# A change to a kernel

A Trainium2 kernel in Tile for eight cores. Each change is traced through the code before it is run; then its result is given, and at the end why.

## The inputs

From the reference program:

~~~python
D_MODEL = 2048
BATCH = 1
SEQ = 128
DEPTH = 2
DEC_BATCH = 1
DEC_SEQ = 512
PAST_LEN = 128
GRID_W = 64
N_HEADS = 16
N_KV_HEADS = 4
HEAD_DIM = 128
GROUP = N_HEADS // N_KV_HEADS
BRANCH = N_HEADS * HEAD_DIM
KV_W = N_KV_HEADS * HEAD_DIM
PROJ_W = 2 * BRANCH + 2 * KV_W
N_MIXERS = 2
N_WINDOW_LAYERS = (DEPTH + 1) // 2
WINDOW = 128
Q_BLOCK = 128
ROPE_THETA = 10000.0
EPS = 1e-6
NEG_INF = -1e30
kernel_name = "hybrid_dit_prefix_window_axial_gqa_step"
_drawn_inputs = setup_float32
def setup_float32(seed: int = 0) -> dict:
    key = jax.random.key(0)
    ks = jax.random.split(key, 14)
    f32 = jnp.float32
    cache_shape = (DEC_BATCH, DEPTH, PAST_LEN, N_KV_HEADS, HEAD_DIM)
    return {
        "x_prompt": jax.random.normal(ks[0], (BATCH, SEQ, D_MODEL), f32),
        "x_sample": jax.random.normal(ks[1], (DEC_BATCH, DEC_SEQ, D_MODEL), f32),
        "c": jax.random.normal(ks[2], (DEC_BATCH, D_MODEL), f32),
        "cache_k": jax.random.normal(ks[3], cache_shape, f32),
        "cache_v": jax.random.normal(ks[4], cache_shape, f32),
        "c_ctx": jax.random.normal(ks[5], (D_MODEL,), f32),
        "norm_g": 1.0 + 0.02 * jax.random.normal(ks[6], (DEPTH, D_MODEL), f32),
        "w_mod": 0.5 * D_MODEL ** -0.5 * jax.random.normal(ks[7], (DEPTH, D_MODEL, 3 * D_MODEL), f32),
        "b_mod": 0.02 * jax.random.normal(ks[8], (DEPTH, 3 * D_MODEL), f32),
        "w_in": D_MODEL ** -0.5 * jax.random.normal(ks[9], (DEPTH, D_MODEL, PROJ_W), f32),
        "q_norm_g": 1.0 + 0.02 * jax.random.normal(ks[10], (DEPTH, HEAD_DIM), f32),
        "k_norm_g": 1.0 + 0.02 * jax.random.normal(ks[11], (DEPTH, HEAD_DIM), f32),
        "sinks": jax.random.normal(ks[12], (N_WINDOW_LAYERS, N_HEADS), f32),
        "w_out": BRANCH ** -0.5 * jax.random.normal(ks[13], (DEPTH, BRANCH, D_MODEL), f32),
    }
def setup_float32(seed=0):
    import zlib
    import numpy as np
    out = dict(_drawn_inputs(seed))
    spreads = {}
    factors = {'cache_k': 5.351,
     'cache_v': 4.281,
     'norm_g': 2.9,
     'q_norm_g': 8.0,
     'k_norm_g': 2.82,
     'sinks': 8.0}
    for name, (base, spread) in spreads.items():
        noise = np.random.default_rng([zlib.crc32(name.encode()), seed]).standard_normal(out[name].shape)
        drawn = base * np.exp(spread * noise) if base else spread * noise
        out[name] = __import__('jax').numpy.asarray(drawn.astype(out[name].dtype))
    for name, factor in factors.items():
        out[name] = (out[name] * factor).astype(out[name].dtype)
    return out
def setup_inputs():
    return {k: jnp.asarray(v).astype(jnp.bfloat16) for k, v in setup_float32(0).items()}
~~~

## The kernel

This version passes the check below. Lines that stand in the diff are not repeated here, as marked.

~~~python
import math
import numpy as np
import ml_dtypes
from concourse import mybir
import concourse.bass as bass
AF = mybir.ActivationFunctionType
ALU = mybir.AluOpType
AX = mybir.AxisListType
BF = mybir.dt.bfloat16
F32 = mybir.dt.float32
HF = mybir.dt.float16
P = 128
NC8 = 8
KT = 16
NCH = 5
EPS = 1e-6
NEG = -1e30
def input_shard_spec():
    r8 = ("core_a", "core_b", "hbm")
    r4 = ("core_a", "core_b")
    return {
        "x_prompt": (None, None, r8),
        "x_sample": (None, None, r8),
        "norm_g": (None, r8),
        "sinks": (None, r8),
        "cache_k": (None, None, None, r4, None),
        "cache_v": (None, None, None, r4, None),
        "w_out": (None, None, r8),
    }
def _consts():
    row = np.repeat(np.arange(8), 64).astype(np.float32)
    col = np.tile(np.arange(64), 8).astype(np.float32)
    inv = (np.float32(10000.0) ** (-np.arange(32, dtype=np.float32) / np.float32(32))).astype(np.float32)
    ang = np.stack([row[:, None] * inv, col[:, None] * inv], axis=1)
    cos, sin = np.cos(ang), np.sin(ang)
    t = np.stack([cos, sin, -sin], axis=0)
    t = t.reshape(3, 4, P, 64).transpose(2, 0, 1, 3).reshape(P, 3 * 4 * 64)
    i = np.arange(P)
    ident = np.eye(P, dtype=np.float32)
    prev = np.where(i[None, :] >= i[:, None], 0.0, NEG)
    nxt = np.where(i[None, :] <= i[:, None], 0.0, NEG)
    m = np.concatenate([ident, prev, nxt], axis=1)
    return np.ascontiguousarray(t.astype(np.float32)), np.ascontiguousarray(m.astype(ml_dtypes.bfloat16))
def kernel(tc, ins, outs):
    nc = tc.nc
    pid = nc.sync.partition_id()
    cs_np, m_np = _consts()
    cs_d = nc.inline_tensor(cs_np, name="rope_tab")
    m_d = nc.inline_tensor(m_np, name="mask_tab")
    def after(ins_, *deps):
        for d in deps:
            tc.add_manual_dep(
                ins_.ins, d.ins.name,
                mybir.DependencyInfo(mybir.DependencyClass.Sync, mybir.DependencyReason.DATA),
                reason="load pacing",
            )
    with (
        tc.sbuf_pool(name="const", bufs=1) as cp,
        tc.sbuf_pool(name="wt", bufs=1) as wp,
        tc.sbuf_pool(name="xch", bufs=1) as xp,
        tc.sbuf_pool(name="act", bufs=1) as ap_,
        tc.sbuf_pool(name="wk", bufs=2) as wk,
        tc.psum_pool(name="ps", bufs=1) as pp,
    ):
        h_all = [xp.tile([P, NC8, 2 * P], HF, name=f"hT_{c}") for c in range(NCH)]
        y_all = [xp.tile([P, NC8, 2 * P], HF, name=f"yT_{c}") for c in range(NCH)]
        hT = [h_all, h_all]
        yT = [y_all, y_all]
        ssq0_all = xp.tile([NC8, NCH * P], F32, name="ssq0_all")
        ssq1_all = [xp.tile([NC8, P], F32, name=f"ssq1_all{c}") for c in range(NCH)]
# ... lines 71 to 83 stand in the diff
            rows = cp.tile([48, P], BF, name="rows")
            nc.sync.dma_start(out=rows[0:16, :], in_=ins["c"][0].rearrange("(k p) -> k p", p=P))
            nc.sync.dma_start(out=rows[16:32, :], in_=ins["c_ctx"].rearrange("(k p) -> k p", p=P))
            nc.sync.dma_start(out=rows[32:36, :], in_=ins["norm_g"].rearrange("l (h p) -> (l h) p", p=P))
            for l in range(2):
                nc.sync.dma_start(
                    out=rows[36 + 6 * l : 42 + 6 * l, :],
                    in_=ins["b_mod"][l].rearrange("(w r) -> w r", w=3)[:, bass.ds(pid * 256, 256)].rearrange(
# ... lines 92 to 117 stand in the diff
                ds = []
                if "z" in what and l not in wz:
                    wz[l] = wp.tile([P, KT, 256], BF, name="wz")
                if "q" in what:
                    ds.append(nc.sync.dma_start(out=wq[l][:, r, 0:256], in_=src[:, r, bass.ds(pid * 256, 256)]))
                if "k" in what:
                    ds.append(nc.sync.dma_start(out=wq[l][:, r, 256:384], in_=src[:, r, bass.ds((pid // 2) * 128 + 4096, 128)]))
                    ds.append(nc.sync.dma_start(out=wq[l][:, r, 384:512], in_=src[:, r, bass.ds((pid // 2) * 128 + 4608, 128)]))
                if "z" in what:
                    ds.append(nc.sync.dma_start(out=wz[l][:, r, :], in_=src[:, r, bass.ds(pid * 256 + 2048, 256)]))
                for d in ds:
                    after(d, *deps)
            def load_wo(l, deps=()):
                src = ins["w_out"][l].rearrange("(k p) c -> p k c", p=P)
                wo[l] = wp.tile([P, KT, 256], BF, name="wo")
# ... lines 133 to 139 stand in the diff
            kctx = cp.tile([P, 2, P], BF, name="kctx")
            vctx = cp.tile([P, 2, P], BF, name="vctx")
            for k in range(0, KT, 4):
                load_win(0, k, 4, what="qk")
            nc.sync.dma_start(out=cst[:], in_=cs_d[:, :].rearrange("p (a b c) -> p a b c", a=3, b=4))
            for l in range(2):
                nc.sync.dma_start(out=gb[l][:, 0, :], in_=ins["q_norm_g"][l : l + 1, :].broadcast_to([P, P]))
                nc.sync.dma_start(out=gb[l][:, 1, :], in_=ins["k_norm_g"][l : l + 1, :].broadcast_to([P, P]))
            nc.sync.dma_start(out=snk[:], in_=ins["sinks"][0:1, :].broadcast_to([P, 2]))
# ... lines 149 to 156 stand in the diff
            nc.vector.memset(eps2[:, 1:2], 128.0 * EPS)
            nc.vector.memset(eps2[:, 2:3], 1.0)
            idh = cp.tile([P, P], HF, name="idh")
            nc.vector.tensor_copy(idh[:], ident)
            ones_b = cp.tile([P, P], BF, name="ones_b")
            nc.vector.memset(ones_b[:], 1.0)
            ones_f = cp.tile([NC8, P], F32, name="ones_f")
            nc.vector.memset(ones_f[:], 1.0)
            def ps(tag="pj", dt=HF):
                if tag == "pj":
                    return pp.tile([P, 512], F32, name="pj", bufs=2)
                if tag == "S":
                    return pp.tile([P, 1024], F32, name="S", bufs=2)
                if tag == "pt":
                    return pp.tile([P, 1024], dt, name="pt", bufs=1)
                if tag == "o":
                    return pp.tile([P, 512], F32, name="o", bufs=1)
            pt = ps("pt", BF)
            nc.tensor.transpose(pt[:, 0:48], rows[:], ident[0:48, 0:48])
            vec = cp.tile([P, 48], F32, name="vec")
            nc.vector.tensor_copy(vec[:], pt[:, 0:48])
            th_c = cp.tile([P, 32], F32, name="th_c")
            nc.vector.tensor_scalar(th_c[:], vec[:, 0:32], -80.0, None, op0=ALU.max)
            nc.scalar.activation(th_c[:], th_c[:], AF.Exp, scale=-1.0)
            nc.scalar.activation(th_c[:], th_c[:], AF.Ln, bias=eps2[:, 2:3])
            nc.scalar.activation(th_c[:], th_c[:], AF.Exp, scale=-1.0)
            sc = cp.tile([P, KT, 2], HF, name="sc")
            nc.vector.tensor_tensor(
                sc[:].rearrange("p k s -> p s k"), th_c[:].rearrange("p (s k) -> p s k", s=2),
                vec[:, 0:32].rearrange("p (s k) -> p s k", s=2), op=ALU.mult
            )
            x0T = ap_.tile([P, 2, NCH * P], BF, name="x0T")
            for g in range(0, 10, 5):
                pt = ps("pt", BF)
                for j in range(5):
                    nc.tensor.transpose(pt[:, j * P : (j + 1) * P], xtok[:, j, (g // 5) * P : (g // 5 + 1) * P], ident)
                nc.vector.tensor_copy(x0T[:, g // 5, :], pt[:, 0 : 5 * P])
            sq0 = ap_.tile([P, 2, NCH * P], BF, name="sq0")
            for h in range(2):
                nc.scalar.activation(sq0[:, h, :], x0T[:, h, :], AF.Square)
            row0 = cp.tile([1, NCH * P], F32, name="row0")
            for a, b in ((0, 512), (512, 640)):
                pr = ps()
                for h in range(2):
                    nc.tensor.matmul(pr[0:1, 0 : b - a], ones_b[:, 0:1], sq0[:, h, a:b], start=h == 0, stop=h == 1)
                nc.vector.tensor_copy(row0[:, a:b], pr[0:1, 0 : b - a])
            bcast(ssq0_all[:], row0[:], "R p f -> S (R p) f")
            modv = {}
            def mod_gemv(l, whichs):
                pm = ps("o")
                for i, (w, h) in enumerate([(w, h) for w in whichs for h in range(2)]):
                    src = wm[l, 2] if w == 2 else wm[l, 0]
                    off = (0 if w == 2 else w * 256) + h * P
                    for k in range(KT):
                        nc.tensor.matmul(
                            pm[:, 2 * i : 2 * i + 2], src[:, k, off : off + P], sc[:, k, :], start=k == 0, stop=k == KT - 1
                        )
                n = 2 * len(whichs)
                m = cp.tile([P, n, 2], F32, name=f"mod{l}_{whichs[0]}")
                b0 = 36 + 6 * l + 2 * whichs[0]
                nc.vector.tensor_tensor(
                    m[:], pm[:, 0 : 2 * n].rearrange("p (i s) -> p i s", s=2),
                    vec[:, b0 : b0 + n].unsqueeze(2).broadcast_to([P, n, 2]), op=ALU.add,
                )
                return m
            def mod_ss(l):
                m = mod_gemv(l, (0, 1))
                a = cp.tile([P, 2, 2], F32, name=f"a{l}")
                for h in range(2):
                    gv = vec[:, 32 + 2 * l + h : 33 + 2 * l + h]
                    nc.vector.tensor_scalar(a[:, h, :], m[:, 2 + h, :], 1.0, gv, op0=ALU.add, op1=ALU.mult)
                nc.vector.tensor_scalar(a[:], a[:], math.sqrt(2048.0), None, op0=ALU.mult)
                modv[l] = (a, m)
            def mod_gate(l):
                m = mod_gemv(l, (2,))
                return m
            def rs_from(pss, n, name):
                rs = wk.tile([P, n], F32, name=name, bufs=2 if n == P else 1)
                nc.scalar.activation(rs[:], pss, AF.Ln, bias=eps2[:, 0:1])
                nc.scalar.activation(rs[:], rs[:], AF.Exp, scale=-0.5)
                return rs
            def h_own(l, c, xT, rs):
                a, m = modv[l]
                s = 1 if c == 0 else 0
                ho = wk.tile([P, 2, P], HF, name="ho", bufs=3)
                for h in range(2):
                    t = wk.tile([P, P], F32, name="ho_t", bufs=2)
                    nc.vector.scalar_tensor_tensor(t[:], xT[:, h, :], a[:, h, s : s + 1], rs, op0=ALU.mult, op1=ALU.mult)
                    nc.vector.tensor_scalar(ho[:, h, :], t[:], m[:, h, s : s + 1], None, op0=ALU.add)
                bcast(hT[l][c][:], ho[:].rearrange("p a b -> p (a b)"), "R p f -> S p R f")
            mod_ss(0)
            rsb0 = []
            for a, b in ((0, 512), (512, 640)):
                pr = ps()
                nc.tensor.matmul(pr[:, 0 : b - a], ones_f[:], ssq0_all[:, a:b], start=True, stop=True)
                rsb0.append(rs_from(pr[:, 0 : b - a], b - a, "rs1" if a else "rs0"))
            for c in range(NCH):
                rs = rsb0[0][:, c * P : (c + 1) * P] if c < 4 else rsb0[1][:, 0:P]
                h_own(0, c, x0T[:, :, c * P : (c + 1) * P], rs)
            def tables(l):
                g3 = cp.tile([P, 3, P], F32, name=f"g3_{l}")
                for i in range(2):
                    nc.gpsimd.tensor_copy(g3[:, i, :], gb[l][:, 0, :])
                nc.gpsimd.tensor_scalar(g3[:, 2, :], gb[l][:, 1, :], math.sqrt(128.0), None, op0=ALU.mult)
                ta = cp.tile([P, 4, 3, P], F32, name="ta")
                tb = cp.tile([P, 4, 3, P], F32, name="tb")
                gv = g3[:].rearrange("p h (a x f) -> p h a x f", a=2, x=2)
                for blk in range(4):
                    tav = ta[:, blk].rearrange("p h (a x f) -> p h a x f", a=2, x=2)
                    tbv = tb[:, blk].rearrange("p h (a x f) -> p h a x f", a=2, x=2)
                    for x in range(2):
                        for dst, which, gx in ((tav, 0, x), (tbv, 2 if x == 0 else 1, 1 - x)):
                            cv = cst[:, which, blk, :].rearrange("p (a f) -> p a f", a=2).unsqueeze(1).broadcast_to([P, 3, 2, 32])
                            nc.gpsimd.tensor_tensor(dst[:, :, :, x, :], cv, gv[:, :, :, gx, :], op=ALU.mult)
                return g3, ta, tb
            nsink = cp.tile([P, 2], F32, name="nsink")
            sinkf = cp.tile([P, 2], F32, name="sinkf")
            nc.vector.tensor_copy(sinkf[:], snk[:])
            nc.vector.tensor_scalar(nsink[:], snk[:], -1.0, None, op0=ALU.mult)
            def layer_attn_in(l):
                g3, ta, tb = tables(l)
                st = {}
                st["kT"] = ap_.tile([P, 6, P], HF, name="kT")
                st["v"] = ap_.tile([P, 5, P], HF, name="v")
                st["qT"] = [ap_.tile([P, 2, P], HF, name=f"qT{c}") for c in range(NCH)]
                st["sz"] = [ap_.tile([P, 2, P], BF, name=f"sz{c}") for c in range(NCH)]
                st["r3"] = [ap_.tile([P, 4], F32, name=f"r3_{c}") for c in range(NCH)]
                st["nr"] = [ap_.tile([P, 2], F32, name=f"nr_{c}") for c in range(NCH)]
                kT, v = st["kT"], st["v"]
                pt = ps("pt", BF)
                nc.tensor.transpose(pt[:, 0:P], kctx[:, l, :], ident)
                nc.vector.tensor_copy(kT[:, 5, :], pt[:, 0:P])
# ... lines 289 to 294 stand in the diff
                            start=k == 0, stop=k == KT - 1,
                        )
                    r3 = st["r3"][c]
                    ss = wk.tile([P, 4], F32, name="ss", bufs=2)
                    junk = wk.tile([P, P], BF, name="junk", bufs=2)
                    for i in range(3):
# ... lines 301 to 309 stand in the diff
                        )
                        nc.vector.scalar_tensor_tensor(
                            qk[:, 2, :], pj[:, 256:384], r3[:, 2:3], g3[:, 2, :], op0=ALU.mult, op1=ALU.mult
                        )
# ... lines 314 to 325 stand in the diff
                        m2 = wk.tile([P, 3, P], F32, name="m2", bufs=2)
                        nc.vector.tensor_tensor(
                            m1[:], pj[:, 0:384].rearrange("p (h d) -> p h d", h=3), ta[:, b], op=ALU.mult
                        )
                        pv = pj[:, 0:384].rearrange("p (h x f) -> p h x f", h=6, x=2)
                        tv = tb[:, b].rearrange("p h (a x f) -> p (h a) x f", a=2, x=2)
# ... lines 332 to 340 stand in the diff
                    nc.vector.tensor_copy(st["qT"][c][:].rearrange("p h t -> p (h t)"), pt[:, 0:256])
                    nc.vector.tensor_copy(kT[:, c, :], pt[:, 256:384])
                def zproj(c):
                    pj = ps()
                    for h in range(2):
                        for k in range(KT):
                            last["z", c] = nc.tensor.matmul(
                                pj[:, h * P : (h + 1) * P], wz[l][:, k, h * P : (h + 1) * P],
                                hT[l][c][:, k // 2, (k % 2) * P : (k % 2 + 1) * P],
                                start=k == 0, stop=k == KT - 1,
                            )
                    th = wk.tile([P, 2, 256], F32, name="th", bufs=1)
                    nc.vector.tensor_scalar(th[:, 0, :], pj[:, 0:256], -80.0, None, op0=ALU.max)
# ... lines 354 to 419 stand in the diff
                        nc.tensor.matmul(
                            o[:, 0:256], vv, PT[:, j].rearrange("p h q -> p (h q)"), start=j == 0, stop=j == len(slots) - 1
                        )
# ... lines 423 to 454 stand in the diff
                cs = slice(c * P, (c + 1) * P)
                for o in range(2):
                    nc.vector.scalar_tensor_tensor(
                        x1T[:, o, cs], pj[:, o * P : (o + 1) * P], gate0[:, o, s : s + 1], x0T[:, o, cs], op0=ALU.mult, op1=ALU.add
# ... lines 459 to 485 stand in the diff
                for h in range(2):
                    dg = wk.tile([P, P], HF, name="dg", bufs=2)
                    nc.vector.tensor_scalar(dg[:], ident, gate1[:, h, s : s + 1], None, op0=ALU.mult)
                    nc.tensor.matmul(pg[:, h * P : (h + 1) * P], ones_b[:], dg[:], start=True, stop=True)
                gt = cp.tile([P, 256], F32, name=f"gateb{s}")
                nc.vector.tensor_copy(gt[:], pg[:, 0:256])
                gateb.append(gt)
            x1tok = ap_.tile([P, NCH, 256], HF, name="xtok")
            for c in range(NCH):
                pt = ps("pt")
# ... lines 496 to 505 stand in the diff
                    nc.tensor.matmul(
                        pj[:, 0:256], yT[1][c][:, k // 2, (k % 2) * P : (k % 2 + 1) * P], wo[1][:, k, :],
                        start=k == 0, stop=k == KT - 1,
                    )
                t = wk.tile([P, 256], F32, name="ot", bufs=2)
                nc.vector.tensor_tensor(t[:], pj[:, 0:256], gateb[s][:], op=ALU.mult)
                oo = wk.tile([P, 256], BF, name="oo", bufs=2)
                nc.vector.tensor_tensor(oo[:], t[:], x1tok[:, c, :], op=ALU.add)
# ... lines 514 to 516 stand in the diff
~~~

## The check

Each version is built for the chip and then run in the instruction-level simulator with its race detector on. The run must end, and the outputs must be finite and agree with the reference within bounds. A version can fail by a data race, a semaphore race, a deadlock, NaN or inf, wrong values, a read of memory that it has not written, or a refusal by the build. The simulator fills memory that was never written with NaN and refuses most reads of bytes that still belong to an earlier tile. Tile gives a tile its slot at its first write; tiles of one tag take their slots in the order in which the code first writes them, while other ready work may be reordered; a deadlock over slots is found when the kernel is built.

## Change 1, to the kernel above

~~~diff
--- before.py
+++ after.py
@@ -71,13 +71,19 @@
         kv_all = [xp.tile([P, NC8, 2 * P], BF, name=f"kv_all{l}") for l in range(2)]
         shared = [t[:] for t in h_all + y_all + ssq1_all + kv_all] + [ssq0_all[:]]
         nsem = 1 + 2 * NCH + 2 * NCH + NCH + 2 + NCH
-        with tc.collective(replica_groups=[list(range(8))], shared_outs=shared, sems=nsem) as cc:
+        with (
+            tc.collective(replica_groups=[list(range(8))], shared_outs=shared, sems=nsem) as cc,
+            tc.manual_schedule(engines={mybir.EngineType.PE}),
+        ):
             sem_i = [0]
             def bcast(dst, src, pattern):
                 s = cc.sems[sem_i[0]]
                 sem_i[0] += 1
                 inc = cc.remote_dma_broadcast_einops(dst, src, remote_sem=s, repeat=pattern)
                 cc.wait_inc(s, inc, acquire=[dst])
+            xtok = ap_.tile([P, NCH, 256], BF, name="xtok")
+            nc.sync.dma_start(out=xtok[:, 0, :], in_=ins["x_prompt"][0])
+            nc.sync.dma_start(out=xtok[:, 1:5, :], in_=ins["x_sample"][0].rearrange("(b p) c -> p b c", p=P))
             msk = cp.tile([P, 3 * P], BF, name="msk")
             ident, mprev, mnext = msk[:, 0:P], msk[:, P : 2 * P], msk[:, 2 * P : 3 * P]
             nc.sync.dma_start(out=msk[:], in_=m_d[:, :])
@@ -92,26 +98,27 @@
                         "w (h p) -> w h p", p=P
                     ),
                 )
-            xtok = ap_.tile([P, NCH, 256], BF, name="xtok")
-            nc.sync.dma_start(out=xtok[:, 0, :], in_=ins["x_prompt"][0])
-            nc.sync.dma_start(out=xtok[:, 1:5, :], in_=ins["x_sample"][0].rearrange("(b p) c -> p b c", p=P))
             wm = {}
             wq = [wp.tile([P, KT, 512], BF, name=f"wq{l}") for l in range(2)]
             wz, wo = {}, {}
-            def load_mod(l, whichs, deps=()):
+            def load_mod(l, whichs, deps=(), step=8, depth=0):
+                hist = []
                 src = ins["w_mod"][l].rearrange("(k p) c -> p k c", p=P)
                 if 2 in whichs:
                     wm[l, 2] = wp.tile([P, KT, 256], BF, name="wm_g")
                 else:
                     wm[l, 0] = wp.tile([P, KT, 512], BF, name="wm_s")
                 for w in whichs:
-                    for k in range(0, KT, 8):
+                    for k in range(0, KT, step):
                         if w == 2:
-                            dst = wm[l, 2][:, k : k + 8, :]
+                            dst = wm[l, 2][:, k : k + step, :]
                         else:
-                            dst = wm[l, 0][:, k : k + 8, w * 256 : (w + 1) * 256]
-                        d = nc.sync.dma_start(out=dst, in_=src[:, k : k + 8, bass.ds(pid * 256 + w * 2048, 256)])
+                            dst = wm[l, 0][:, k : k + step, w * 256 : (w + 1) * 256]
+                        d = nc.sync.dma_start(out=dst, in_=src[:, k : k + step, bass.ds(pid * 256 + w * 2048, 256)])
                         after(d, *deps)
+                        if depth and len(hist) >= depth:
+                            after(d, hist[-depth])
+                        hist.append(d)
             def load_win(l, k, n, deps=(), what="qkvz"):
                 src = ins["w_in"][l].rearrange("(k p) c -> p k c", p=P)
                 r = slice(k, k + n)
@@ -133,7 +140,9 @@
                 for k in range(0, KT, 8):
                     d = nc.sync.dma_start(out=wo[l][:, k : k + 8, :], in_=src[:, k : k + 8, :])
                     after(d, *deps)
-            load_mod(0, (0, 1))
+            load_mod(0, (0, 1), step=4, depth=3)
+            for k in range(0, KT, 8):
+                load_win(0, k, 8, what="z")
             cst = cp.tile([P, 3, 4, 64], F32, name="cst")
             gb = [cp.tile([P, 2, P], BF, name=f"gb{l}") for l in range(2)]
             snk = cp.tile([P, 2], BF, name="snk")
@@ -149,8 +158,6 @@
             for l in range(2):
                 nc.sync.dma_start(out=kctx[:, l, :], in_=ins["cache_k"][0, l, :, 0, :])
                 nc.sync.dma_start(out=vctx[:, l, :], in_=ins["cache_v"][0, l, :, 0, :])
-            for k in range(0, KT, 8):
-                load_win(0, k, 8, what="z")
             nc.scalar.preload_act_table_set("natural_log_exp_and_others")
             eps2 = cp.tile([P, 3], F32, name="eps2")
             nc.vector.memset(eps2[:, 0:1], 2048.0 * EPS)
@@ -289,6 +296,7 @@
                 last = {}
                 def qkv(c):
                     pj = ps()
+                    st["pj", c] = pj
                     for k in range(KT):
                         last["qkv", c] = nc.tensor.matmul(
                             pj[:], hT[l][c][:, k // 2, (k % 2) * P : (k % 2 + 1) * P], wq[l][:, k, :],
@@ -301,9 +309,9 @@
                         nc.scalar.activation(junk[:], pj[:, i * P : (i + 1) * P], AF.Square, accum_out=ss[:, i : i + 1])
                     nc.scalar.activation(ss[:, 0:3], ss[:, 0:3], AF.Ln, bias=eps2[:, 1:2])
                     nc.scalar.activation(r3[:, 0:3], ss[:, 0:3], AF.Exp, scale=-0.5)
-                    nc.vector.tensor_scalar(st["nr"][c][:], r3[:, 0:2], -1.0, None, op0=ALU.mult)
                     nc.scalar.activation(v[:, c, :], pj[:, 384:512], AF.Copy)
-                    qk = wk.tile([P, 3, P], HF, name="qk", bufs=2)
+                    qk = wk.tile([P, 3, P], HF, name="qk", bufs=3)
+                    st["qk", c] = qk
                     if c == 0:
                         nc.vector.tensor_tensor(
                             qk[:, 0:2, :], pj[:, 0:256].rearrange("p (h d) -> p h d", h=2), g3[:, 0:2, :], op=ALU.mult
@@ -314,12 +322,7 @@
                         kvo = wk.tile([P, 2, P], BF, name="kvo", bufs=1)
                         nc.gpsimd.tensor_copy(kvo[:, 0, :], qk[:, 2, :])
                         nc.gpsimd.tensor_copy(kvo[:, 1, :], v[:, c, :])
-                        bcast(kv_all[l][:], kvo[:].rearrange("p a b -> p (a b)"), "R p f -> S p R f")
-                        for i in range(2):
-                            nc.sync.dma_start(
-                                out=outs[2 + i][0, l],
-                                in_=kv_all[l][:].rearrange("p (j two) f -> p j two f", two=2)[:, :, 0, i * P : (i + 1) * P],
-                            )
+                        st["kvo"] = kvo
                     else:
                         b = c - 1
                         m1 = wk.tile([P, 3, P], F32, name="m1", bufs=2)
@@ -332,9 +335,19 @@
                         mv = m2[:].rearrange("p h (a x f) -> p (h a) x f", a=2, x=2)
                         for x in range(2):
                             nc.vector.tensor_tensor(mv[:, :, x, :], pv[:, :, 1 - x, :], tv[:, :, x, :], op=ALU.mult)
-                        nc.vector.tensor_tensor(qk[:, 0:2, :], m1[:, 0:2, :], m2[:, 0:2, :], op=ALU.add)
                         nc.vector.tensor_tensor(m1[:, 2, :], m1[:, 2, :], m2[:, 2, :], op=ALU.add)
                         nc.scalar.activation(qk[:, 2, :], m1[:, 2, :], AF.Copy, scale=r3[:, 2:3])
+                        nc.vector.tensor_tensor(qk[:, 0:2, :], m1[:, 0:2, :], m2[:, 0:2, :], op=ALU.add)
+                    nc.vector.tensor_scalar(st["nr"][c][:], r3[:, 0:2], -1.0, None, op0=ALU.mult)
+                def kvout():
+                    bcast(kv_all[l][:], st["kvo"][:].rearrange("p a b -> p (a b)"), "R p f -> S p R f")
+                    for i in range(2):
+                        nc.sync.dma_start(
+                            out=outs[2 + i][0, l],
+                            in_=kv_all[l][:].rearrange("p (j two) f -> p j two f", two=2)[:, :, 0, i * P : (i + 1) * P],
+                        )
+                def tr(c):
+                    qk = st["qk", c]
                     pt = ps("pt")
                     for i in range(3):
                         nc.tensor.transpose(pt[:, i * P : (i + 1) * P], qk[:, i, :], idh[:])
@@ -354,66 +367,77 @@
                     nc.scalar.activation(th[:, 1, :], th[:, 0, :], AF.Exp, scale=-1.0)
                     nc.scalar.activation(th[:, 1, :], th[:, 1, :], AF.Ln, bias=eps2[:, 2:3])
                     nc.scalar.activation(th[:, 1, :], th[:, 1, :], AF.Exp, scale=-1.0)
-                    nc.vector.tensor_tensor(
+                    nc.gpsimd.tensor_tensor(
                         st["sz"][c][:].rearrange("p h t -> p (h t)"), th[:, 1, :], th[:, 0, :], op=ALU.mult
                     )
-                def attn(c):
+                def keys(c):
                     if c == 0:
-                        slots, masks = [0], {}
-                    elif l == 0:
+                        return [0], {}
+                    if l == 0:
                         lo, hi = max(1, c - 1), min(4, c + 1)
-                        slots = list(range(lo, hi + 1)) + [5]
                         masks = {}
                         if c - 1 >= 1:
                             masks[c - 1] = mprev
                         if c + 1 <= 4:
                             masks[c + 1] = mnext
+                        return list(range(lo, hi + 1)) + [5], masks
+                    return [1, 2, 3, 4, 5], {}
+                def smax(c, h):
+                    slots, masks = keys(c)
+                    n = len(slots) * P
+                    S = ps("S")
+                    q = st["qT"][c][:, h, :]
+                    j = 0
+                    while j < len(slots):
+                        s0 = slots[j]
+                        if s0 in masks:
+                            nc.tensor.matmul(S[:, j * P : (j + 1) * P], q, kT[:, s0, :], start=True, stop=False)
+                            nc.tensor.matmul(S[:, j * P : (j + 1) * P], ident, masks[s0], start=False, stop=True)
+                            j += 1
+                            continue
+                        e = j
+                        while e < len(slots) and slots[e] == s0 + (e - j) and slots[e] not in masks and (e // 4) == (j // 4):
+                            e += 1
+                        nc.tensor.matmul(
+                            S[:, j * P : e * P], q, kT[:, s0 : s0 + e - j, :].rearrange("p a b -> p (a b)"),
+                            start=True, stop=True,
+                        )
+                        j = e
+                    rm = wk.tile([P, 4], F32, name="rm", bufs=6)
+                    nc.vector.reduce_max(rm[:, 0:1], S[:, 0:n], axis=AX.X)
+                    if l == 0:
+                        nc.vector.tensor_scalar(
+                            rm[:, 1:2], rm[:, 0:1], st["nr"][c][:, h : h + 1], nsink[:, h : h + 1], op0=ALU.mult, op1=ALU.min
+                        )
                     else:
-                        slots, masks = [1, 2, 3, 4, 5], {}
+                        nc.vector.tensor_scalar(rm[:, 1:2], rm[:, 0:1], st["nr"][c][:, h : h + 1], None, op0=ALU.mult)
+                    Pm = wk.tile([P, 5 * P], HF, name="Pm", bufs=4)
+                    nc.scalar.activation(
+                        Pm[:, 0:n], S[:, 0:n], AF.Exp, bias=rm[:, 1:2], scale=st["r3"][c][:, h : h + 1], accum_out=rm[:, 2:3]
+                    )
+                    if l == 0:
+                        nc.scalar.activation(rm[:, 3:4], sinkf[:, h : h + 1], AF.Exp, bias=rm[:, 1:2])
+                        nc.gpsimd.tensor_tensor(rm[:, 2:3], rm[:, 2:3], rm[:, 3:4], op=ALU.add)
+                    nc.vector.reciprocal(rm[:, 3:4], rm[:, 2:3])
+                    nc.gpsimd.tensor_scalar(Pm[:, 0:n], Pm[:, 0:n], rm[:, 3:4], None, op0=ALU.mult)
+                    st["Pm", c, h] = Pm
+                def ptr(c, h):
+                    slots, _ = keys(c)
                     n = len(slots) * P
-                    PT = wk.tile([P, 5, 2, P], HF, name="PT", bufs=2)
-                    for h in range(2):
-                        S = ps("S")
-                        q = st["qT"][c][:, h, :]
-                        j = 0
-                        while j < len(slots):
-                            s0 = slots[j]
-                            if s0 in masks:
-                                nc.tensor.matmul(S[:, j * P : (j + 1) * P], q, kT[:, s0, :], start=True, stop=False)
-                                nc.tensor.matmul(S[:, j * P : (j + 1) * P], ident, masks[s0], start=False, stop=True)
-                                j += 1
-                                continue
-                            e = j
-                            while e < len(slots) and slots[e] == s0 + (e - j) and slots[e] not in masks and (e // 4) == (j // 4):
-                                e += 1
-                            nc.tensor.matmul(
-                                S[:, j * P : e * P], q, kT[:, s0 : s0 + e - j, :].rearrange("p a b -> p (a b)"),
-                                start=True, stop=True,
-                            )
-                            j = e
-                        rm = wk.tile([P, 4], F32, name="rm", bufs=4)
-                        nc.vector.reduce_max(rm[:, 0:1], S[:, 0:n], axis=AX.X)
-                        if l == 0:
-                            nc.vector.tensor_scalar(
-                                rm[:, 1:2], rm[:, 0:1], st["nr"][c][:, h : h + 1], nsink[:, h : h + 1], op0=ALU.mult, op1=ALU.min
-                            )
-                        else:
-                            nc.vector.tensor_scalar(rm[:, 1:2], rm[:, 0:1], st["nr"][c][:, h : h + 1], None, op0=ALU.mult)
-                        Pm = wk.tile([P, 5 * P], HF, name="Pm", bufs=3)
-                        nc.scalar.activation(
-                            Pm[:, 0:n], S[:, 0:n], AF.Exp, bias=rm[:, 1:2], scale=st["r3"][c][:, h : h + 1], accum_out=rm[:, 2:3]
-                        )
-                        if l == 0:
-                            nc.scalar.activation(rm[:, 3:4], sinkf[:, h : h + 1], AF.Exp, bias=rm[:, 1:2])
-                            nc.vector.tensor_tensor(rm[:, 2:3], rm[:, 2:3], rm[:, 3:4], op=ALU.add)
-                        nc.vector.reciprocal(rm[:, 3:4], rm[:, 2:3])
-                        nc.vector.tensor_scalar(Pm[:, 0:n], Pm[:, 0:n], rm[:, 3:4], None, op0=ALU.mult)
-                        pt = ps("pt")
-                        for j in range(len(slots)):
-                            nc.tensor.transpose(pt[:, j * P : (j + 1) * P], Pm[:, j * P : (j + 1) * P], idh[:])
-                        nc.vector.tensor_copy(
-                            PT[:, 0 : len(slots), h, :], pt[:, 0:n].rearrange("p (j q) -> p j q", q=P)
-                        )
+                    if h == 0:
+                        st["PT", c] = wk.tile([P, 5, 2, P], HF, name="PT", bufs=2)
+                    PT, Pm = st["PT", c], st["Pm", c, h]
+                    pt = ps("pt")
+                    for j in range(len(slots)):
+                        nc.tensor.transpose(pt[:, j * P : (j + 1) * P], Pm[:, j * P : (j + 1) * P], idh[:])
+                    src = pt[:, 0:n].rearrange("p (j q) -> p j q", q=P)
+                    if h == 0:
+                        nc.vector.tensor_copy(PT[:, 0 : len(slots), h, :], src)
+                    else:
+                        nc.scalar.activation(PT[:, 0 : len(slots), h, :], src, AF.Copy)
+                def pv(c):
+                    slots, _ = keys(c)
+                    PT = st["PT", c]
                     o = ps("o")
                     for j, s0 in enumerate(slots):
                         vv = vctx[:, l, :] if s0 == 5 else v[:, s0, :]
@@ -423,32 +447,36 @@
                     yo = wk.tile([P, 256], HF, name="yo", bufs=3)
                     nc.vector.tensor_tensor(yo[:], o[:, 0:256], st["sz"][c][:].rearrange("p h t -> p (h t)"), op=ALU.mult)
                     bcast(yT[l][c][:], yo[:], "R p f -> S p R f")
-                return qkv, zproj, attn, last
-            qkv, zproj, attn, last = layer_attn_in(0)
-            for c in range(NCH):
-                qkv(c)
-            d0 = last["qkv", 0]
-            load_mod(0, (2,), deps=[d0])
-            load_wo(0, deps=[last["qkv", 1]])
-            zproj(0)
-            attn(0)
-            load_mod(1, (0, 1), deps=[last["qkv", 3]])
-            for c in range(1, NCH):
-                zproj(c)
-                attn(c)
+                def run(text):
+                    for tok in text.split():
+                        f, a = tok[0], [int(x) for x in tok[1:]]
+                        {"Q": qkv, "T": tr, "Z": zproj, "S": smax, "X": ptr, "V": pv}[f](*a)
+                return run, kvout, last
+            run, kvout, last = layer_attn_in(0)
+            run("Z0 Z1 Z2 Z3 Z4 Q0 Q1 T0 S00 S01")
+            load_mod(0, (2,), deps=[last["z", 4]])
+            load_wo(0, deps=[last["z", 4]])
+            load_mod(1, (0, 1), deps=[last["qkv", 0]])
+            run("Q2 T1 X00 X01 V0")
+            kvout()
+            run("S10")
+            run("Q3 T2 S11 S20 X10")
+            for k in range(0, KT, 4):
+                load_win(1, k, 4, what="z" if k == 99 else "qk", deps=[last["qkv", 2 if k < 8 else 3]])
+            run("Q4 X11 V1 T3 S21 S30 X20")
             gate0 = mod_gate(0)
-            for k in range(0, KT, 4):
-                load_win(1, k, 4, what="qk", deps=[last["z", 1 if k < 8 else 2]])
+            run("T4 S31 X21 V2")
             mod_ss(1)
+            run("S40 X30 S41 X31 V3")
             x1T = ap_.tile([P, 2, NCH * P], F32, name="x1T")
             x1b = ap_.tile([P, 2, NCH * P], HF, name="sq0")
-            lastO = None
-            for c in range(NCH):
+            o0 = {}
+            def O0(c):
                 s = 1 if c == 0 else 0
                 pj = ps()
                 for o in range(2):
                     for k in range(KT):
-                        lastO = nc.tensor.matmul(
+                        o0["last", c] = nc.tensor.matmul(
                             pj[:, o * P : (o + 1) * P], wo[0][:, k, o * P : (o + 1) * P],
                             yT[0][c][:, k // 2, (k % 2) * P : (k % 2 + 1) * P], start=k == 0, stop=k == KT - 1,
                         )
@@ -459,27 +487,49 @@
                     )
                 sq = wk.tile([P, 2, P], BF, name="sq1", bufs=2)
                 nc.scalar.activation(sq[:], x1T[:, :, cs], AF.Square)
-                nc.scalar.activation(x1b[:, :, cs], x1T[:, :, cs], AF.Copy)
+                nc.gpsimd.tensor_copy(x1b[:, :, cs], x1T[:, :, cs])
+                o0["sq", c] = sq
+            def R0(c):
                 pr = ps("o")
+                sq = o0["sq", c]
                 for o in range(2):
                     nc.tensor.matmul(pr[0:1, 0:P], ones_b[:, 0:1], sq[:, o, :], start=o == 0, stop=o == 1)
                 row = wk.tile([1, P], F32, name="row1", bufs=2)
                 nc.vector.tensor_copy(row[:], pr[0:1, 0:P])
                 bcast(ssq1_all[c][:], row[:], "R p f -> S (R p) f")
+            def B0(c):
                 pr2 = ps("o")
                 nc.tensor.matmul(pr2[:, 0:P], ones_f[:], ssq1_all[c][:], start=True, stop=True)
                 rs = rs_from(pr2[:, 0:P], P, "rs1")
-                h_own(1, c, x1T[:, :, cs], rs[:])
-                if c == 0:
-                    for k in range(0, KT, 8):
-                        load_win(1, k, 8, what="z", deps=[lastO])
-                if c == 1:
-                    load_mod(1, (2,), deps=[lastO])
+                h_own(1, c, x1T[:, :, c * P : (c + 1) * P], rs[:])
+            O0(0)
+            run("X40")
+            O0(1)
+            R0(0)
+            run("X41 V4")
+            O0(2)
+            R0(1)
+            B0(0)
+            for k in range(0, KT, 8):
+                load_win(1, k, 8, what="z", deps=[last["z", 4]])
+            load_mod(1, (2,), deps=[o0["last", 0]])
+            O0(3)
+            R0(2)
+            B0(1)
+            O0(4)
+            R0(3)
+            B0(2)
             load_wo(1)
-            qkv, zproj, attn, last = layer_attn_in(1)
-            for c in range(NCH):
-                qkv(c)
+            run, kvout, last = layer_attn_in(1)
+            run("Q0")
+            R0(4)
+            B0(3)
+            run("Q1 T0")
+            B0(4)
+            run("Q2 T1 S00 S01 Z0 Q3 T2 X00 X01 V0")
+            kvout()
             gate1 = mod_gate(1)
+            run("Q4 T3 Z1 T4 S10")
             gateb = []
             for s in range(2):
                 pg = ps("o")
@@ -496,10 +546,7 @@
                 for h in range(2):
                     nc.tensor.transpose(pt[:, h * P : (h + 1) * P], x1b[:, h, c * P : (c + 1) * P], idh[:])
                 nc.vector.tensor_copy(x1tok[:, c, :], pt[:, 0:256])
-            for c in range(NCH):
-                zproj(c)
-                attn(c)
-            for c in range(NCH):
+            def O1(c):
                 s = 1 if c == 0 else 0
                 pj = ps()
                 for k in range(KT):
@@ -514,3 +561,11 @@
                 bcast(h_all[c][:].bitcast(BF), oo[:], "R p f -> S p R f")
                 dst = outs[0][0] if c == 0 else outs[1][0, (c - 1) * P : c * P, :]
                 nc.sync.dma_start(out=dst, in_=h_all[c][:].bitcast(BF).rearrange("p r f -> p (r f)"))
+            run("S11 Z2 X10 S20 X11 V1 S21 Z3 X20 S30 X21 V2 S31 Z4 X30 S40 X31 V3 S41")
+            O1(0)
+            run("X40")
+            O1(1)
+            run("X41 V4")
+            O1(2)
+            O1(3)
+            O1(4)
~~~

### Trace

1. The hunks, in order.
 - `manual_schedule` for PE; the `xtok` load moves earlier.
 - `load_mod` gains `step` and `depth`; the `wz` load moves ahead of the tables.
 - `qkv` loses its transposes. They become `tr(c)`, which writes `st["qT"]` and `kT`; `qk` goes to 3 buffers.
 - `kvout` holds the `kv_all` broadcast and its output DMAs.
 - `sz`, the sink add, the `Pm` scaling and the `x1b` copy move to GpSimd.
 - `attn` splits into `keys`, `smax`, `ptr` and `pv`; `rm` gets 6 buffers, `Pm` 4.
 - `run(text)` calls these in a written order, for both layers.
 - The output projection of layer 0 splits into `O0`, `R0`, `B0`; that of layer 1 becomes `O1`.

2. `load_mod(0, (0, 1), step=4, depth=3)`: for each w, k is 0, 4, 8, 12, so 8 DMAs of `[P, 4, 256]`. `hist` runs across both w. DMA 3 waits on `hist[-3]`, which is DMA 0; DMA 7 waits on DMA 4. Each edge points backward, so no cycle arises. Destinations cover k 0..15 and columns 0..511 once. Closed by `dst = wm[l, 0][:, k : k + step, w * 256 : (w + 1) * 256]`.

3. Operands moved to GpSimd: `th`, `sz`, `rm`, `Pm`, `x1T` and `x1b` are tiles of SBUF pools. The Trainium skill's PSUM page bars GpSimd from PSUM, and none of these lies there. The new PSUM read `nc.scalar.activation(PT[...], src, AF.Copy)` is on ScalarE, which may read PSUM. Legal.

4. PSUM: `pj` two banks, `S` two tiles of 4 KiB, four banks, `pt` and `o` one each, eight in all. The tags are unchanged.

5. Do rotating tiles block PE, now in written order? `Pm` in layer 0: S00 and S01 are taken, X00 and X01 release them. Then S10, S11, S20 are live, three, before X10. X11 leaves only 20; S21 and S30 make three; X20 leaves two; S31 makes three; X21, S40, X30, S41, X31 follow. Three at most against `bufs=4`. `qk` holds two at most (Q0 Q1 T0 Q2 T1). `PT` is taken at X(c,0) and freed at V(c), in order 0 to 4. No slot cycle appears here.

6. Does the new order keep each producer of `kT` ahead of its readers? In layer 0 `keys(c)` gives `lo, hi = max(1, c - 1), min(4, c + 1)` and returns `list(range(lo, hi + 1)) + [5]`:
 - c=0: [0]
 - c=1: [1, 2, 5]
 - c=2: [1, 2, 3, 5]
 - c=3: [2, 3, 4, 5]
 - c=4: [3, 4, 5]
 The writers of `kT` are the context copy `nc.vector.tensor_copy(kT[:, 5, :], pt[:, 0:P])` and, in `tr(c)`, `nc.vector.tensor_copy(kT[:, c, :], pt[:, 256:384])`. So `smax(c, h)` needs T up to min(4, c + 1) traced before it.

7. Running the strings of layer 0.
 - `"Z0 ... Q0 Q1 T0 S00 S01"`: S00 needs slot 0, written by T0. Good.
 - `"Q2 T1 X00 X01 V0"`: slot 1 is now written.
 - `run("S10")`: token `f="S"`, `a=[1, 0]`, so `smax(1, 0)`. Slots [1, 2, 5], with `masks[2] = mnext`. Written so far in `kT`: 0, 1, 5. Slot 2 is written by T2, which is in the next string, `"Q3 T2 S11 S20 X10"`.

8. Is slot 2 filled in another way? In the old code all five `qkv(c)` calls, transposes included, came before `attn(0)`, which filled `kT` 0..4. That loop is gone. `kT` is `ap_.tile([P, 6, P], HF, name="kT")`, first created in layer 0, so no earlier `kT` tile stood in its slot. The omitted lines beside the context copy precede `qkv` and cannot hold token block 2, whose `qk` comes only from Q2 and whose transpose the diff puts in `tr`. Nothing writes slot 2 before S10.

9. Could scheduling put T2's copy before S10's matmul? Dependencies follow trace order: the read of slot 2 is traced before the write, so the write waits on the read. PE is also held to written order, with T2's transposes behind S10. For j=1, `s0=2` is in `masks`, and `nc.tensor.matmul(S[:, P : 2 * P], q, kT[:, 2, :], start=True, stop=False)` takes 128 columns of unwritten bytes as its moving operand. The mask matmul adds onto that result and cannot hide it; `reduce_max(rm[:, 0:1], S[:, 0:n])` with n=384 reads it next.

10. Is it an isolated token? S20 needs slot 3, but T3 stands only in `"Q4 X11 V1 T3 S21 S30 X20"`. S30 needs slot 4, but T4 opens the string after. S11, S21, S31, S40 and S41 come after their writers. So the h=0 half of c=1, 2 and 3 reads one transpose too early.

11. Layer 1 as a comparison: its c≥1 slots are 1..5, and S10 comes after T4 in `"Q4 T3 Z1 T4 S10"`. S00 follows T0. Those hold. `v` holds too: V1 comes after Q2, V2 after Q3, and V3 after Q4.

12. Remaining places. `h_all` is shared by both layers: `h_own(1, 0)` in `B0(0)` is traced after Z4 and Q4 of layer 0. `wz` for layer 1 waits on `last["z", 4]`. `kvout` reads `st["kvo"]`, filled in `qkv(0)`. In `qkv`, the local `pv = pj[...]` shadows only inside that function, so `"V": pv` stays the outer function. `B0(c)` always follows `R0(c)`, which broadcasts `ssq1_all[c]`. Each broadcast still takes one semaphore in trace order, the same on every core.

13. Weighing: one fault is certain on every schedule, the read of `kT[:, 2, :]` by `smax(1, 0)` before any write. It comes first in layer 0, ahead of the like reads in S20 and S30. Its bytes are NaN fill, so NaN would follow in S and in `Pm`, but the cause and the first event are the read of never-written memory. The forecast is a failure by an unwritten read, with NaN on the way as the nearest alternative label.

Verdict before the run: it reads memory that it has not written, or goes out of bounds (chance of passing: 4 in 100).

### Result

The version read memory that it had not written, or went out of bounds.

~~~text
concourse.bass_interp.WorkerFailure: Worker process crashed during simulation: 1 (exit code 1), 2 (exit code 1), 3 (exit code 1), 4 (exit code 1), 5 (exit code 1), 6 (exit code 1), 7 (exit code 1), 8 (exit code 1)
Worker 1 raised RuntimeError: Attempt to read data for sbuf tensor kT_393 (id: 71) accessed memory that's uninitialized
(The other workers' errors are in this exception's `raised`, and on stderr.)
~~~

## Trying a fix

Step 7 found this: the message's uninitialized `kT_393` is layer 0's `kT`, whose slot 2 `S10` reads before T2. Step 10's S20 and S30 have the same slip. The repair puts T2, T3 and T4 ahead of them, retaining the written PE schedule.

~~~diff
--- before.py
+++ after.py
@@ -460,11 +460,10 @@
             run("Q2 T1 X00 X01 V0")
             kvout()
-            run("S10")
-            run("Q3 T2 S11 S20 X10")
+            run("Q3 T2 S10 S11 X10")
             for k in range(0, KT, 4):
                 load_win(1, k, 4, what="z" if k == 99 else "qk", deps=[last["qkv", 2 if k < 8 else 3]])
-            run("Q4 X11 V1 T3 S21 S30 X20")
+            run("Q4 X11 V1 T3 S20 S21 X20")
             gate0 = mod_gate(0)
-            run("T4 S31 X21 V2")
+            run("T4 S30 S31 X21 V2")
             mod_ss(1)
             run("S40 X30 S41 X31 V3")
~~~

Each layer 0 `smax` now follows the `tr` calls that fill its slots, and each X still follows its S. At most three `Pm` tiles are live against four, and two `qk` against three, so the new order brings no slot cycle. Tile sizes and semaphore order stay as they were. The remaining risk is a fault that the early crash hid, perhaps in a cross-core reuse of `h_all` or `y_all`; their broadcasts appear ordered behind peers' reads. Chance of passing: 84 in 100.

The patched version passed the check.

The run confirms that the layer 0 reads now follow their writes, and that the early crash hid no further fault that this check finds; the patched version was not run on a chip. The patch cures the fault, moving S10, S20 and S30 behind T2, T3 and T4. It gives up S10 ahead of Q3 and the placing of the next block's head 0 scores ahead of X10 and X20. The three moves were run together, so none is proven alone. The printed order also allows another repair, which was not run: T2, T3 and T4 each moved up to stand right after Q2, Q3 and Q4, with S10, S20 and S30 behind them. That would keep S10 ahead of Q3 and S20 and S30 ahead of X10 and X20.

## Why change 1 failed

The deciding rule comes from the code's trace order and the checker's stated rule on unwritten memory: Tile orders accesses as the code traces them, so a read traced first does not wait for a later write. Before the change, all five `qkv(c)` calls, transposes included, stood ahead of `attn(0)`. A chip would be harmed as well (not run): head 0 of three token blocks would be scored against whatever bytes lay in the next token block of `kT`.

The trace in hindsight. Steps 6 to 9 decided it: the slots of `keys(c)` set against the order of the T and S tokens. Step 10 rightly adds S20 and S30, which the patched version also moves. Step 6 ends on a rule that is too wide: for c=0 the slots are `[0]`, so `smax(0, h)` needs T0 alone and not T1, as step 7 then applies it. Step 8 wrongly speaks of omitted lines beside the context copy: lines 289 to 294 stand in the diff, and they are `last = {}` and the head of `qkv`, which write nothing to `kT`. Its conclusion holds, and the result agrees with it: nothing else had filled the block.

To carry over. When a loop that filled all blocks of a tile is split into a hand-written token order, list for every reader token the blocks its index function returns, neighbours included, and check that each block's writer token stands earlier.
